# A change to a kernel

A Trainium2 kernel in raw Bass. Each change is traced through the code before it is run; then its result is given, and at the end why.

## The inputs

From the reference program:

~~~python
D_MODEL = 1024
BATCH = 1
SEQ = 256
DEPTH = 2
N_MIXERS = 4
D_FF = 2816
N_MOD = 9
EPS = 1e-6
Q_BLOCK = 128
GRID_W = 64
POOL_WINDOWS = (2, 4, 8, 16)
N_POOL = len(POOL_WINDOWS)
POOL_GROUP = D_MODEL // N_POOL
DIFF_HEADS = 8
DIFF_HEAD_DIM = D_MODEL // DIFF_HEADS // 2
DIFF_V_DIM = 2 * DIFF_HEAD_DIM
ROPE_THETA = 500000.0
ROT_DIM = DIFF_HEAD_DIM // 4
GQA_HEADS = 8
GQA_KV_HEADS = 2
GQA_HEAD_DIM = D_MODEL // GQA_HEADS
GQA_GROUP = GQA_HEADS // GQA_KV_HEADS
GQA_Q_DIM = GQA_HEADS * GQA_HEAD_DIM
GQA_KV_DIM = GQA_KV_HEADS * GQA_HEAD_DIM
AXIAL_THETA = 10000.0
AXIAL_DIM = GQA_HEAD_DIM // 2
CONV_WIDTH = 3
DEPTH_2 = 1
A_HEADS = 8
A_HEAD_DIM = 64
A_WIDTH = A_HEADS * A_HEAD_DIM
MOBA_BLOCK = 256
MOBA_TOPK = 3
MOBA_QCHUNK = 32
ROPE_THETA_2 = 10000.0
B_HEADS = 4
B_HEAD_DIM = 128
B_WIDTH = B_HEADS * B_HEAD_DIM
MLSTM_CHUNK = 64
CONV_WIDTH_2 = 4
D_FF_2 = ((8 * D_MODEL + 3 * 256 - 1) // (3 * 256)) * 256
NORM_EPS = 1e-6
IN_WIDTH = sum(IN_SIZES)
def setup_inputs(seed=0):
    out = dict(first_inputs(seed))
    for name, value in second_inputs(seed + 1).items():
        if name != "x":
            out[name + "_2"] = value
    return out
def setup_inputs(seed=0):
    import zlib
    import numpy as np
    out = dict(_drawn_inputs(seed))
    spreads = {}
    factors = {'norm_mix_g_2': 5.071,
     'b_igate_2': 200.0,
     'mlstm_norm_g_2': 23.625,
     'norm_ffn_g_2': 11.063,
     'norm_final_g_2': 21.585}
    for name, (base, spread) in spreads.items():
        noise = np.random.default_rng([zlib.crc32(name.encode()), seed]).standard_normal(out[name].shape)
        drawn = base * np.exp(spread * noise) if base else spread * noise
        out[name] = __import__('jax').numpy.asarray(drawn.astype(out[name].dtype))
    for name, factor in factors.items():
        out[name] = (out[name] * factor).astype(out[name].dtype)
    return out
~~~

## The kernel

This version passes the check below. Parts that the changes do not touch are left out, as marked.

~~~python
import math
from collections import namedtuple
from contextlib import ExitStack
import numpy as np
import concourse.bass as bass
from concourse import mybir
F32 = mybir.dt.float32
F32R = mybir.dt.float32r
ALU = mybir.AluOpType
ACT = mybir.ActivationFunctionType
AX = mybir.AxisListType
P = 128
D = 1024
S = 256
TB = S // P
KT = D // P
# ... lines 17 to 26 left out
A, B, T, M = 4, 5, 6, 7
WINDOWS = (2, 4, 8, 16)
H1, HD1 = 8, 64
ROT = HD1 // 4
HA, HDA = 8, 64
HB, HDB = 4, 128
LAM_INIT = 0.8 - 0.6 * math.exp(-0.3 * 1)
# ... lines 34 to 54 left out
    def seen(self, name):
        n = self.n.get(name, 0)
        return n if self.i is None else self.i * self.per[name] + n
# ... lines 58 to 99 left out
def build(nc, d, out):
# ... lines 101 to 105 left out
    with ctx:
# ... lines 107 to 139 left out
        C_NORM, C_C, C_MIX, C_FFN, C_CONV, C_POOL, C_FINAL = 0, 48, 56, 64, 72, 104, 112
# ... lines 141 to 167 left out
        mixed = ar.take(KT * S).rearrange("p (k s) -> p k s", k=KT)
# ... lines 169 to 171 left out
        qkv = ar.take(TB * 3 * D).rearrange("p (t n) -> p t n", t=TB)
# ... lines 173 to 178 left out
        subln = ar.take(P)
        rope1 = ar.take(32).rearrange("p (c t j) -> p c t j", c=2, t=2)
        lamrow = ar.take(256)
        lamt = ar.take(128)
# ... lines 183 to 215 left out
        lam = small[:, 0:8]
# ... lines 217 to 222 left out
        filled = {b: sem(f"filled{b}") for b in (A, B, T, M)}
        xt_done, xn_dve, xn_act = sem("xt_done"), sem("xn_dve"), sem("xn_act")
        drained = {b: sem(f"drained{b}") for b in (A, B, T, M)}
# ... lines 226 to 242 left out
        row_landed, band_landed, attn_landed, mix_landed, late_landed = (
            sem("row_landed"), sem("band_landed"), sem("attn_landed"), sem("mix_landed"), sem("late_landed"))
# ... lines 245 to 251 left out
        lam_prod, lam_exp = sem("lam_prod"), sem("lam_exp")
# ... lines 253 to 258 left out
        gated, gab_ready, pick_landed = sem("gated"), sem("gab_ready"), sem("pick_landed")
# ... lines 260 to 286 left out
        START = {"ffn0": 0, "pool": 33, "ffn1": 34, "ffn2": 67, "qkv": 100, "wo": 112, "ffn3": 116, "in": 149,
# ... lines 288 to 296 left out
        WEIGHTS_AT, ATT_T = (3, 5, 7, 9, 11, 13, 15, 16), 17
# ... lines 298 to 305 left out
        class Chain:
            def __init__(self, eng, s):
                self.eng, self.s, self.n = eng, s, 0
            def link(self, ins):
                ins.then_inc(self.s, 1)
                self.n += 1
            def wait(self):
                self.eng.wait_ge(self.s, self.n)
# ... lines 314 to 407 left out
        def _(pe):
# ... lines 409 to 414 left out
            def bank(b):
                f = n.next(b)
                if f.first:
                    pe.wait_ge(drained[b], f.at)
                return ps[:, b, :]
# ... lines 420 to 763 left out
            def diff_attention():
# ... lines 765 to 777 left out
                def turn_qk(h):
                    pe.wait_ge(roped, 2 * (h // 2 + 1))
                    o = bank(T)
                    for i, c0 in enumerate((0, D)):
                        for t in range(TB):
                            mm = pe.transpose(o[:, (2 * i + t) * P:(2 * i + t + 1) * P],
                                              qkv[:, t, c0 + h * P:c0 + (h + 1) * P], ident[:, :])
# ... lines 785 to 794 left out
                def turn_weights(h):
                    pe.wait_ge(mix_ready, 2 * h + 2)
                    o = bank(T)
                    for t in range(TB):
                        for k in range(TB):
                            mm = pe.transpose(o[:, (2 * t + k) * P:(2 * t + k + 1) * P],
# ... lines 801 to 817 stand in the diff
                    if k == 0 and c == 0:
                        sums_free(t, s)
                        pe.wait_ge(qkv_read[t], 4)
                    pe.wait_ge(nt_lo, 4 * again + 2 * k + t + 1)
# ... lines 822 to 829 left out
                for h in range(8):
                    b, half = h // 2, h % 2
                    group(b, half, 0)
                    if 2 <= h <= 5:
                        mix(h - 2)
                    turn_qk(h)
                    if h == 7:
                        pe.wait_ge(heads_normed, 8)
                        again, s = n.next("turned").at, n.next("sums").at
                        for t in range(TB):
                            pe.wait_ge(qkv_read[t], 3)
                            for q in range(4):
                                mm = pe.transpose(ps[:, 2 * t + 1, q * P:(q + 1) * P], qkv[:, t, q * P:(q + 1) * P], ident[:, :])
                            mm.then_inc(early_turned, 1)
                    group(b, half, 1)
                    scores(h)
                    if h:
                        turn_weights(h - 1)
                out_half(0, 0, 0)
# ... lines 849 to 857 stand in the diff
                for t, b in enumerate((A, B)):
                    turn_four(b, t, lambda t, q: qkv[:, t, (4 + q) * P:(5 + q) * P])
                gate_row(mod_cols(1, 5), 0, M)
                gate_row(mod_cols(1, 5), 1, T)
# ... lines 862 to 867 left out
            def second_mix():
# ... lines 869 to 896 left out
                def turn_gates():
                    pe.wait_ge(gated, 1)
# ... lines 899 to 1087 left out
        def _(act):
# ... lines 1089 to 1098 left out
            def split(k):
                for _ in range(k):
                    make_hi()
            def pass_by(*banks):
                for b in banks:
                    n.next(b)
                    if b in (A, B):
                        n.next(f"filled {b}")
            def full(b):
                pass_by(b)
                act.wait_ge(filled[b], n.seen(f"filled {b}" if b in (A, B) else b))
                return ps[:, b, :]
# ... lines 1111 to 1179 left out
            def join(g_cols, shift, splits, tail=None, silu_at=None):
                j = n.next("join").at
                squares(0)
                ahead = min(splits[0], 1)
                split(ahead)
                scaled_rows(0)
                split(splits[0] - ahead)
                if tail is not None:
                    gated_half(1, full_at(B, tail + 1))
                    second_half(0, j, g_cols, shift)
                    one_hi(0, 1)
                    x_hi(0, j)
                    split(splits[1])
                else:
                    split(splits[1])
                    second_half(0, j, g_cols, shift)
                    x_hi(0, j)
                split(splits[2])
                if silu_at is not None:
                    nc.scalar.activation(warm[:, silu_at:silu_at + 1], ident[:, 0:1], ACT.Silu)
                squares(1)
                split(splits[3])
                scaled_rows(1)
                return j
# ... lines 1204 to 1277 left out
            def blocks_head(j, g_cols, p, keep, first=1, ahead=1):
                keep(0, 0, full(A))
                split(first)
                second_half(1, j, *g_cols)
                x_hi(1, j)
                pass_by(B)
                split(ahead)
                keep(0, 1, full_at(A, p + 1))
                split(1)
                n.next(B)
# ... lines 1288 to 1318 left out
            def ffn(f, j, cols_, gated):
# ... lines 1320 to 1331 left out
                gated_half(0, full(A))
                one_hi(0, 0)
                if gated:
# ... lines 1335 to 1338 left out
                if f == 0:
                    act.wait_ge(shift_landed, 16)
                    act.wait_ge(pcols_ready, 1)
                    for k in range(KT):
                        nc.scalar.activation(mixed[:, k, :], mixed[:, k, :], ACT.Copy, scale=mod_cols(0, 3)[:, k:k + 1])\
                          .then_inc(shift_ready, 1)
                return START[f"ffn{f}"] + 29
# ... lines 1346 to 1348 left out
            def pool():
                squares(0)
                split(2)
                gated_half(1, full_at(B, START["ffn0"] + 30))
# ... lines 1353 to 1358 left out
                pass_by(A, B, T)
                row = n.next("gate")
                act.wait_ge(gate_used, 2 * row.at)
                for g in range(4):
# ... lines 1363 to 1365 left out
                    nc.scalar.activation(nth[:, 2 * g:2 * g + 2, :], mixed[:, 2 * g:2 * g + 2, :], ACT.Copy)\
                      .then_inc(pool_hi, 1)
                split(1)
            def diff_attention(j, g_cols, shift):
                def keep(b, t, o):
                    nc.scalar.activation(pair_of(t, 0), o.rearrange("p (g n) -> p g n", g=2), ACT.Copy).then_inc(drained[A], 1)
                def block(b):
# ... lines 1373 to 1376 left out
                    else:
                        e = nc.scalar.activation(qkv[:, 0, 2 * D + BLK:3 * D], o, ACT.Copy)
                    e.then_inc(qkv_read[0], 1)
                def turned_qk(h):
                    o = full(T)
                    nc.scalar.activation(qkT[:, h % 2, 0:S], o[:, 0:S], ACT.Copy, scale=HD1 ** -0.5)
                    nc.scalar.activation(qkT[:, h % 2, S:2 * S], o[:, S:2 * S], ACT.Copy).then_inc(drained[T], 1)
                def exps(h):
                    if h:
                        act.wait_ge(mix_ready, 2 * h)
                    for c, b in enumerate((A, B)):
                        act.wait_ge(top_ready, 2 * h + c + 1)
                        o = full(b)
# ... lines 1390 to 1393 left out
                            if t:
                                e.then_inc(drained[b], 1)
                def weights(h):
                    o = full(T)
# ... lines 1398 to 1415 stand in the diff
                    exps(h)
                    if h % 2 == 0:
                        block(h // 2)
                    if 1 <= h <= 4:
                        mixed(h - 1)
# ... lines 1421 to 1426 left out
                                                 ACT.Copy).then_inc(nt_hi, 1)
                    split(1)
                weights(6)
                exps(7)
# ... lines 1431 to 1437 stand in the diff
                turned_half_hi(1, 1, B)
                row = n.next("gate")
                act.wait_ge(gate_used, 2 * row.at)
                gate_row(0, M, 1.0)
                gate_row(1, T, 1.0)
            def second_mix(j, g_cols):
                def keep(b, t, o):
                    nc.scalar.activation(convin[:, b, t, :], o, ACT.Copy).then_inc(drained[A], 1)
                def pad(i, b):
                    o = full(b)
# ... lines 1448 to 1451 left out
                def convolved(first, last):
                    for i in range(first, last):
# ... lines 1454 to 1459 left out
                def others(b, dst, func=ACT.Copy):
                    act.wait_ge(w_used, START["in"] + 2 * b + 7)
                    nc.scalar.activation(dst, ps[:, 2 + (b + 1) % 2, :], func).then_inc(blk_read[1], 1)
                blocks_head(j, (g_cols, None), START["in"], keep, 0, 2)
# ... lines 1464 to 1470 left out
                pass_by(A)
                act.wait_ge(filled[A], n.seen(f"filled {A}"))
                own.link(nc.scalar.activation(r0, ps[0:4, A, S:2 * S], ACT.Abs))
                own.wait()
                own.link(nc.scalar.activation(r0, r0, ACT.Exp, scale=-1.0))
                own.wait()
# ... lines 1477 to 1490 left out
                def decays(h):
                    pass_by(T, A)
                    act.wait_ge(decay_in, h + 1)
                    nc.scalar.activation(decay, decay, ACT.Exp, scale=-1.0).then_inc(decay_out, 1)
                def head(h):
                    o = full(B)
# ... lines 1497 to 1506 left out
                def turned_pair():
                    o = full(T)
# ... lines 1509 to 1525 left out
                for h in range(HA + 1):
                    if 0 < h < HA and h % 2 == 0:
# ... lines 1528 to 1531 left out
                    if h:
                        e = h - 1
                        c, p = 2 * (e % 2), pa2[e % 2]
                        pass_by(A)
                        act.wait_ge(top_ready, 2 * H1 + e + 1)
# ... lines 1537 to 1544 left out
                        if e == HA - 1:
                            turned_half_hi(0, 1, T)
                        o = full(M)
                        nc.scalar.activation(paT, o[:, 0:3 * P], ACT.Copy).then_inc(drained[M], 1)
                        pass_by(B)
                    if h < HA:
# ... lines 1551 to 1561 left out
                pass_by(A, B)
# ... lines 1563 to 1572 left out
            pass_by(A)
            norm = scol, mod_cols(0, 0)
# ... lines 1575 to 1578 left out
            j = n.next("join").at
            ffn(0, j, norm, True)
            pool()
            norm = scol, mod_cols(0, 6)
            j = join(*norm, (0, 0, 0, 1))
            at = ffn(1, j, norm, True)
            norm = scol, mod_cols(1, 0)
            j = join(*norm, (2, 1, 1, 0), tail=at)
            at = ffn(2, j, norm, True)
            norm = scol, mod_cols(1, 3)
# ... lines 1589 to 1595 stand in the diff
            second_mix(j, norm[0])
            norm = cols[:, C_FFN:C_FFN + KT], None
            j = join(*norm, (2, 0, 1, 0), silu_at=1)
            at = ffn(4, j, norm, False)
# ... lines 1600 to 1604 left out
        def _(dve):
# ... lines 1606 to 1615 left out
            def split(k):
                for _ in range(k):
                    make_lo()
            def pass_by(*banks):
                for b in banks:
                    n.next(b)
                    if b in (A, B):
                        n.next(f"filled {b}")
            def full(b):
                pass_by(b)
                dve.wait_ge(filled[b], n.seen(f"filled {b}" if b in (A, B) else b))
                return ps[:, b, :]
# ... lines 1628 to 1631 left out
            def add_chunk(first=None, halves=(0, 1), of=None):
                c = n.next("chunk") if of is None else of
                for k in (k for h in halves for k in range(4 * h, 4 * h + 4)):
                    if first is None:
# ... lines 1636 to 1642 left out
                    if k == 0:
                        e = v.tensor_scalar(acc, src[0][:, 0, :], cact[:, 0:1], None, ALU.mult)
                    else:
                        dve.wait_ge(acc_step, c.at * KT + k)
                        e = v.scalar_tensor_tensor(acc, src[k // 4][:, k % 4, :], cact[:, k:k + 1], acc, ALU.mult, ALU.add)
                    e.then_inc(acc_step, 1)
                return c
            def keep_chunk(at):
                o = full(M)
                v.tensor_tensor(modc[:, bass.ds(at, 4)], o[:, 0:4], modb[:, bass.ds(at, 4)], ALU.add)\
                 .then_inc(drained[M], 1)
            def keep_turned(at):
                o = full(M)
                c = n.next("sum")
                v.tensor_reduce(csum, o.rearrange("p (q n) -> p q n", q=MCH // P), AX.X, ALU.add).then_inc(csum_done, 1)
                dve.wait_ge(csum_done, c.at + 1)
                v.tensor_tensor(modc[:, bass.ds(at, 4)], csum, modb[:, bass.ds(at, 4)], ALU.add)\
# ... lines 1660 to 1665 left out
            def product(j, b):
                s = n.next("silu")
                dve.wait_ge(silu_done, s.at + 1)
                v.tensor_tensor(sil[:, j, :], sil[:, j, :], ps[:, b, FFW:2 * FFW], ALU.mult).then_inc(drained[b], 1)
# ... lines 1670 to 1713 left out
            def scaled_tiles(k0, j):
                k = slice(k0, k0 + 4)
                own.link(v.scalar_tensor_tensor(scol[:, k], mod_cols(0, 1)[:, k], 1.0, norm_col(0, 0)[:, k], ALU.add, ALU.mult))
                own.wait()
# ... lines 1718 to 1846 left out
            def joined(t, last, gated=(M, B)):
# ... lines 1848 to 1850 left out
                else:
                    dve.wait_ge(w_used, last + 2)
                o = ps[:, 2 * t:2 * t + 2, :].rearrange("p b n -> p (b n)")
                if gated:
# ... lines 1855 to 1857 left out
                    v.tensor_tensor(xnt[:, t, :], o, gate[:, :], ALU.mult).then_inc(sums_read[t], 1)
                    dve.wait_ge(sums_read[t], s.at + 1)
                    v.engine_nop().then_inc(gate_used, 1)
                    v.tensor_tensor(x[:, t, :], x[:, t, :], xnt[:, t, :], ALU.add).then_inc(x_ready, 1)
                else:
                    v.tensor_tensor(x[:, t, :], x[:, t, :], o, ALU.add).then_inc(sums_read[t], 1)
# ... lines 1864 to 1866 left out
            def gained(t):
# ... lines 1868 to 1870 left out
                v.tensor_tensor(xnt[:, t, :], x[:, t, :], row, ALU.mult).then_inc(z_ready, 1)
            def normalized(t):
                v.scalar_tensor_tensor(x[:, t, :], x[:, t, :], rstd[:, t:t + 1], row, ALU.mult, ALU.mult).then_inc(x_normed, 1)
            def norm_cols(g_cols, scale):
                dve.wait_ge(drained[M], n.seen(M))
                own.link(v.scalar_tensor_tensor(scol[:, :], scale, 1.0, g_cols, ALU.add, ALU.mult))
                own.wait()
            def first_half(t, j, g_cols, shift):
                dve.wait_ge(xt_done, 4 * j + 2 * t + 1)
                for k in range(4):
                    e = v.tensor_scalar(xnt[:, t, k * P:(k + 1) * P], ps[:, 2 * t, k * P:(k + 1) * P],
                                        g_cols[:, k:k + 1], None if shift is None else shift[:, k:k + 1],
                                        ALU.mult, *(() if shift is None else (ALU.add,)))
# ... lines 1884 to 1891 left out
            def pool_join(g_cols, shift, scale, last):
                j = n.next("join").at
                norm_cols(g_cols, scale)
                v.engine_nop().then_inc(g_ready, 1)
                joined(0, last, (M, M))
                joined(1, last, (M, M))
# ... lines 1898 to 1904 left out
            def join(g_cols, shift, splits, last, gated=(M, B), scale=None, tail=False):
                j = n.next("join").at
                if scale is not None:
                    norm_cols(g_cols, scale)
                    g_cols = scol[:, :]
                v.engine_nop().then_inc(g_ready, 1)
                joined(0, last, gated)
                split(splits[0])
                n.next("rstd")
                if tail:
                    n.next(B)
                    product(1, B)
                first_half(0, j, g_cols, shift)
                if tail:
                    one_lo(0, 1)
                x_lo(0)
                split(splits[1])
                joined(1, last, gated)
                split(splits[2])
                n.next("rstd")
                return j, (g_cols, shift)
            def final_join(g_cols, last):
                j = n.next("join").at
                own.link(v.tensor_tensor(scol[:, :], g_cols, cols[:, C_FINAL:C_FINAL + KT], ALU.mult))
                own.wait()
                v.engine_nop().then_inc(g_ready, 1)
                joined(0, last)
# ... lines 1932 to 1939 left out
                x_lo(0)
                joined(1, last)
                gained(1)
# ... lines 1943 to 1954 stand in the diff
                split(1)
            def turned_half_lo(t, h, b):
                pass_by(b)
# ... lines 1958 to 1966 left out
            def scaled_band(t):
                dve.wait_ge(rstd_done, n.next("rstd").at + 1)
                v.tensor_scalar(band[:, 0:2, t, :], band[:, 0:2, t, :], rstd[:, t:t + 1], None, ALU.mult).then_inc(band_v, 1)
            def mix(g):
                o = full((A, B, T)[g]) if g < 3 else ps[:, 1, :]
                if g == 3:
                    dve.wait_ge(pool_diff, 1)
                for k in (2 * g, 2 * g + 1):
                    v.scalar_tensor_tensor(mixed[:, k, :], o[:, (k % 2) * S:(k % 2 + 1) * S], scol[:, k:k + 1], mixed[:, k, :],
                                           ALU.mult, ALU.add).then_inc(pool_mixed, 1)
                if g < 3:
                    dve.wait_ge(pool_mixed, 2 * g + 2)
                    v.engine_nop().then_inc(drained[(A, B, T)[g]], 1)
            def mixed_lo(g):
                dve.wait_ge(pool_hi, g + 1)
                v.tensor_tensor(ntl[:, 2 * g:2 * g + 2, :], mixed[:, 2 * g:2 * g + 2, :],
                                nth[:, 2 * g:2 * g + 2, :].bitcast(F32), ALU.subtract).then_inc(pool_lo, 1)
            def pool():
                joined(0, START["pool"] - 1)
# ... lines 1986 to 1994 left out
                joined(1, START["pool"] - 1)
# ... lines 1996 to 1998 left out
                mix(0)
                mix(1)
                mixed_lo(0)
                mix(2)
                mixed_lo(1)
                mix(3)
                mixed_lo(2)
                mixed_lo(3)
                pass_by(M, M)
            def diff_attention(j, cols_):
                def keep(b, t, o):
                    v.tensor_copy(qkv[:, t, 2 * D:2 * D + BLK], o).then_inc(drained[B], 1)
                def others(b):
                    dve.wait_ge(w_used, START["qkv"] + 2 * b + 7)
                    o = ps[:, 2 + (b + 1) % 2, :]
                    if b < 3:
                        e = v.tensor_copy(pair_of(1, b + 1), o.rearrange("p (g n) -> p g n", g=2))
# ... lines 2016 to 2030 stand in the diff
                own.link(v.tensor_scalar(lam[:, 5:6], lam[:, 4:5], LAM_INIT, None, ALU.subtract))
                own.wait()
                turns = n.seen(T)
                def tops(h):
                    for c, b in enumerate((A, B)):
                        o = full(b)
                        if h:
                            dve.wait_ge(drained[B], n.seen(B) - (b == B))
                        v.tensor_reduce(top[:, 2 * c:2 * c + 2], o.rearrange("p (t k) -> p t k", t=TB), AX.X,
                                        ALU.max, negate=True).then_inc(top_ready, 1)
                def weigh(h):
                    dve.wait_ge(drained[A], n.seen(A))
                    dve.wait_ge(drained[B], n.seen(B))
                    own.link(v.reciprocal(inv, total))
                    own.wait()
                    own.link(v.tensor_scalar(invl[:, 0:2], inv[:, 2:4], lam[:, 5:6], None, ALU.mult))
                    own.wait()
                    if h:
                        dve.wait_ge(filled[T], turns + WEIGHTS_AT[h - 1])
                    for t in range(TB):
                        own.link(v.tensor_scalar(av[:, t, :], pr[:, 0, t, :], inv[:, t:t + 1], None, ALU.mult))
                    own.wait()
                    for t in range(TB):
                        v.scalar_tensor_tensor(av[:, t, :], pr[:, 1, t, :], invl[:, t:t + 1], av[:, t, :],
                                               ALU.mult, ALU.add).then_inc(mix_ready, 1)
                def normed_head(h):
                    dve.wait_ge(heads_rstd, h + 1)
                    for t in range(TB):
                        o = qkv[:, t, h * P:(h + 1) * P]
                        v.scalar_tensor_tensor(o, o, hss[:, 8 * t + h:8 * t + h + 1], subln, ALU.mult, ALU.mult)\
# ... lines 2061 to 2072 left out
                            dve.wait_ge(nt_hi, n.next("turned half").at + 1)
                            v.tensor_tensor(ntl[:, 0:4, t * P:(t + 1) * P],
                                            ps[:, 2 * t + 1, :].rearrange("p (k s) -> p k s", k=4),
                                            nth[:, 0:4, t * P:(t + 1) * P].bitcast(F32), ALU.subtract).then_inc(nt_lo, 1)
# ... lines 2077 to 2083 stand in the diff
            def second_mix(j, cols_):
                def keep(b, t, o):
                    v.tensor_copy(convin[:, b, t, :], o).then_inc(drained[B], 1)
                def others(b, dst):
                    dve.wait_ge(w_used, START["in"] + 2 * b + 7)
                    v.tensor_copy(dst, ps[:, 2 + (b + 1) % 2, :]).then_inc(blk_read[1], 1)
                p = START["in"]
                pass_by(A)
                dve.wait_ge(rstd_done, n.seen("rstd"))
                split(1)
                first_half(1, j, *cols_)
# ... lines 2095 to 2097 left out
                keep(1, 0, full(B))
                split(3)
                n.next(A)
                o = full(M)
                dve.wait_ge(mix_landed, 16 * 4)
                v.tensor_tensor(gz, o[:, 0:16].rearrange("p (t g) -> p t g", t=TB),
                                gbias.unsqueeze(1).to_broadcast([P, TB, 8]), ALU.add).then_inc(gated, 1)
# ... lines 2105 to 2108 left out
                own.link(v.memset(vbx[:, :, :, P:P + 1], 1.0))
                own.wait()
                there = []
                for b in (T, A):
                    pass_by(b)
                    there.append((b, n.seen(b)))
                def convolve(first, last):
                    for i in range(first, last):
# ... lines 2117 to 2119 left out
                        for tap in range(4):
                            g = cols[:, C_CONV + 8 * tap + k:C_CONV + 8 * tap + k + 1]
                            src = pads[k][:, tap:tap + S]
                            if tap == 0:
                                own.link(v.tensor_scalar(qkc[:, k, :], src, g, None, ALU.mult))
                                own.wait()
                            elif tap < 3:
                                own.link(v.scalar_tensor_tensor(qkc[:, k, :], src, g, qkc[:, k, :], ALU.mult, ALU.add))
                                own.wait()
                            else:
                                v.scalar_tensor_tensor(qkc[:, k, :], src, g, qkc[:, k, :], ALU.mult, ALU.add)\
                                 .then_inc(conv_sum, 1)
                convolve(0, 2)
                keep(1, 1, full_at(B, p + 3))
                split(1)
                for b in (T, B):
                    pass_by(b)
# ... lines 2137 to 2142 left out
                o = full(A)
                i_row, f_row = o[0:4, 0:S], o[0:4, S:2 * S]
                dve.wait_ge(rows_act, 1)
                own.link(v.tensor_scalar(r1, f_row, 0.0, None, ALU.min))
                own.wait()
                own.link(v.tensor_tensor(r1, r1, r0, ALU.subtract))
                own.wait()
                own.link(v.tensor_tensor_scan(r2, ones[0:4, 0:1].to_broadcast([4, S]), r1, 0.0, ALU.mult, ALU.add))
                own.wait()
                own.link(v.tensor_tensor(r3, i_row, r2, ALU.subtract))
                own.wait()
                v.engine_nop().then_inc(drained[A], 1)
                own.link(v.tensor_tensor_scan(r0, r3, r3, 0.0, ALU.max, ALU.max))
                own.wait()
                own.link(v.tensor_tensor(r1, r2, r0, ALU.add))
                own.wait()
# ... lines 2159 to 2170 left out
                def decays(h):
                    o = full(T)
                    if h:
                        own.wait()
# ... lines 2175 to 2182 left out
                def decayed(h):
# ... lines 2184 to 2188 left out
                    own.wait()
                    v.engine_nop().then_inc(drained[A], 1)
                    v.engine_nop().then_inc(sc_ready, 1)
                def denominators(h):
                    pass_by(B)
# ... lines 2194 to 2196 left out
                    own.link(v.tensor_tensor(total[:, 0:2], total[:, 0:2], agate[:, 1, :, h], ALU.max))
                    own.wait()
# ... lines 2199 to 2218 left out
                def branch_gains():
                    for t in range(TB):
                        dve.wait_ge(blk_read[t], 5)
                    own.link(v.tensor_tensor(obt, obt, norm_b.unsqueeze(1).to_broadcast([P, TB, 512]), ALU.mult))
                    own.wait()
                def masked(h):
# ... lines 2225 to 2227 left out
                    o = full(A)
                    diag = o.rearrange("p (a b k) -> p a b k", a=2, b=2)[:, :, 0, :]
                    own.link(v.tensor_tensor(diag, diag, mask_q.unsqueeze(1).to_broadcast([P, 2, P]), ALU.add))
                    own.wait()
                    own.link(v.tensor_reduce(top[:, c:c + 1], o[:, 0:P], AX.X, ALU.max, negate=True))
                    v.tensor_reduce(top[:, c + 1:c + 2], o[:, P:3 * P], AX.X, ALU.max, negate=True)\
                     .then_inc(top_ready, 1)
                def weighted(h, a):
                    c = 2 * (h % 2)
                    dve.wait_ge(drained[A], a)
                    own.link(v.reciprocal(inv[:, c:c + 2], total[:, c:c + 2]))
                    own.wait()
                    n.next(M)
                    o = full(B)
                    for t in range(TB):
                        e2 = v.tensor_scalar(qkva[:, t, h * 64:(h + 1) * 64], o[:, t * 64:(t + 1) * 64],
                                             inv[:, c + t:c + t + 1], None, ALU.mult)
                    e2.then_inc(drained[B], 1)
                def branch_norm():
                    dve.wait_ge(heads_rstd, H1 + 1)
                    for t in range(TB):
                        own.link(v.tensor_tensor(hb[:, :, t, :], hb[:, :, t, :],
                                                 hss[:, 4 * t:4 * t + 4].unsqueeze(2).to_broadcast([P, HB, P]), ALU.mult))
                    own.wait()
                    for t in range(TB):
                        e = v.tensor_tensor(hb[:, :, t, :], hb[:, :, t, :], obt[:, t, :].rearrange("p (h n) -> p h n", h=HB), ALU.mult)
                        if t:
                            e.then_inc(y_done, 1)
                for h in range(HA):
                    if h == 0:
                        denominators(3)
# ... lines 2259 to 2265 stand in the diff
                        branch_norm()
# ... lines 2267 to 2273 stand in the diff
                def gated_branch(t):
                    s = n.next(f"sums {t}")
                    if t == 0:
                        dve.wait_ge(sums_done, s.at + 1)
                    else:
                        dve.wait_ge(w_used, START["in"] + 25)
                    for c in range(2):
                        sig = gab[:, t, 2 * BLK:3 * BLK] if c == 0 else gab2[:, t, :]
                        own.link(v.tensor_tensor(xnt[:, t, c * BLK:(c + 1) * BLK], ps[:, 2 * t + c, :], sig, ALU.mult))
                    own.wait()
                    v.engine_nop().then_inc(sums_read[t], 1)
                def merge(c, t):
                    b = (A, B)[c]
                    sig = gab[:, t, c * BLK:(c + 1) * BLK]
                    o = full_at(b, START["in"] + 24 + c) if t else full(b)
                    own.link(v.tensor_tensor(sig, o, sig, ALU.mult))
                    own.wait()
                    v.engine_nop().then_inc(drained[b], 1)
                    own.link(v.tensor_tensor(xnt[:, t, c * BLK:(c + 1) * BLK], xnt[:, t, c * BLK:(c + 1) * BLK],
                                             sig, ALU.add))
                    if c:
                        own.wait()
# ... lines 2296 to 2316 left out
            o = full(A)
# ... lines 2318 to 2326 left out
            def normed(layer, j):
                return {"g_cols": norm_col(layer, j), "shift": mod_cols(layer, 3 * j), "scale": mod_cols(layer, 3 * j + 1)}
            j, norm = n.next("join").at, (scol[:, :], mod_cols(0, 0))
            ffn(0, j, norm, True)
            pool()
            j, norm = pool_join(**normed(0, 2), last=START["ffn1"] - 1)
# ... lines 2333 to 2341 stand in the diff
            j, norm = join(cols[:, C_FFN:C_FFN + KT], None, splits=(1, 1, 0), last=START["ffn4"] - 1, gated=None)
            ffn(4, j, norm, False)
            for t in range(TB):
                joined(t, START["end"] - 1, None)
# ... lines 2346 to 2351 left out
                v.scalar_tensor_tensor(xnt[:, t, :], x[:, t, :], rstd[:, t:t + 1], row, ALU.mult, ALU.mult)\
                 .then_inc(y_ready, 1)
        @block.gpsimd
        def _(pool):
# ... lines 2356 to 2390 left out
            def rms_of(t, turn=True, two_norms=False):
                r = n.next("rstd").at
                pool.wait_ge(sq_done, r + 1)
                g.tensor_scalar(ss[:, t:t + 1], ss[:, t:t + 1], 1.0 / D, EPS, ALU.mult, ALU.add)\
                 .then_inc(rstd_v, 1)
                pool.wait_ge(rstd_v, r + 1)
                if two_norms:
                    pool.wait_ge(zq_done, t + 1)
                    g.tensor_scalar(ssg[:, t:t + 1], ss[:, t:t + 1], EPS, ssg[:, t:t + 1], ALU.mult, ALU.add)\
# ... lines 2400 to 2405 left out
                if turn:
                    pool.wait_ge(rstd_done, r + 1)
                    g.tensor_scalar(rdiag[:, t * P:(t + 1) * P], ident[:, :], rstd[:, t:t + 1], None, ALU.mult)\
# ... lines 2409 to 2414 left out
            def head_rms(sums, k):
                own.link(g.tensor_scalar(sums, sums, 1.0 / P, EPS, ALU.mult, ALU.add))
                own.wait()
                g.tensor_tensor(sums, sums, power[:, 0:1].to_broadcast([P, k]), ALU.pow).then_inc(heads_rstd, 1)
            def rope(x1, x2, cos, sin, tmp):
                own.wait()
                g.tensor_tensor(tmp[0], x1, cos, ALU.mult)
                g.tensor_tensor(tmp[1], x2, sin, ALU.mult)
                g.tensor_tensor(tmp[2], x2, cos, ALU.mult)
                own.link(g.tensor_tensor(tmp[3], x1, sin, ALU.mult))
                own.wait()
                g.tensor_tensor(x1, tmp[0], tmp[1], ALU.subtract)
                own.link(g.tensor_tensor(x2, tmp[2], tmp[3], ALU.add))
            def skip(k=1, **kw):
                for name, b in (("a", A), ("b", B), ("t", T), ("m", M)):
                    n.n[b] = n.n.get(b, 0) + kw.get(name, 0) * k
            def banks_of(f, gated=True):
                skip(a=11, b=11 + gated - (f == 0), t=14 - (f == 0),
                     m=2 * (f == 0) + len(MOD_STEP[f]) + sum(bool(m[f]) for m in (MOD_HEAD, MOD_TURN, MOD_NINTH, MOD_LAST)) + (2 * TURNS if MOD_LOOP[f] else 0)
                     + gated)
            def join(two_norms=False):
                rms(turn=False, two_norms=two_norms)
# ... lines 2437 to 2451 left out
            skip(a=1, m=6)
# ... lines 2453 to 2461 left out
            pool.dma_start(mixed.rearrange("p k s -> p (k s)"), broadcast(d["bsum"], KT * S)).then_inc(shift_landed, 16)
            load_chunk(*MOD_LAST[0], behind=1)
            pool.wait_ge(drained[M], n.seen(M) + 4)
            g.tensor_tensor(pcol, mod_cols(0, 5), cols[:, C_POOL:C_POOL + KT], ALU.mult).then_inc(pcol_ready, 1)
# ... lines 2466 to 2469 left out
            skip(a=1, b=1, t=1, m=3)
            join()
# ... lines 2472 to 2477 left out
            pool.dma_start(subln, broadcast(d["diff_subln_g"], P)).then_inc(attn_landed, 16)
            pool.dma_start(rope1.rearrange("p c t j -> p (c t j)"), d["rope1"]).then_inc(attn_landed, 16)
            pool.dma_start(lamrow, broadcast(d["diff_lambda"].rearrange("a j -> (a j)"), 256)).then_inc(attn_landed, 16)
            load_chunk(*MOD_HEAD[2])
            join()
            load_chunks(2)
            banks_of(2)
            join()
            pool.wait_ge(attn_landed, 48)
            half = ROT // 2
            def rope_heads(t, f):
                heads = qkv[:, t, 0:2 * D].rearrange("p (i f h j) -> p i f h j", i=2, f=4, j=HD1)[:, :, f]
                shape = [P, 2, 4, half]
                c, s = (rope1[:, e, t, :].unsqueeze(1).unsqueeze(1).to_broadcast(shape) for e in range(2))
                tmp = [xn[:, 64 * e:64 * (e + 1)].rearrange("p (i h j) -> p i h j", i=2, j=half) for e in range(4)]
# ... lines 2493 to 2500 stand in the diff
                pool.wait_ge(drained[A], n.seen(A))
                pool.wait_ge(nt_lo, 14 + 2 * t)
                rope_heads(t, 0)
# ... lines 2504 to 2506 left out
            outs = n.seen(M)
            rope_pair(0, 1)
            rope_pair(1, 1)
            rms_of_head(0, outs + 1)
            rope_pair(0, 2)
            rms_of_head(1, outs + 2)
            rope_pair(1, 2)
            rms_of_head(2, outs + 3)
# ... lines 2515 to 2523 stand in the diff
            banks_of(3)
            pool.wait_ge(drained[M], n.seen(M) - 1)
            pool.dma_start(row, broadcast(d["final_g"], D)).then_inc(row_landed, 16)
            pool.dma_start(mask_q, d["mask_q"]).then_inc(mask_landed, 16)
# ... lines 2528 to 2533 left out
            join(two_norms=True)
            skip(b=3)
# ... lines 2536 to 2538 left out
            for i in range(2):
                for t in range(TB):
# ... lines 2541 to 2543 left out
                    c, s = (rope2[:, e, t, :].unsqueeze(1).to_broadcast([P, HA, half]) for e in range(2))
                    rope(heads[:, :, 0:half], heads[:, :, half:HDA], c, s, rope_tmp)
                    own.wait()
# ... lines 2547 to 2549 left out
            skip(b=HB)
            pool.wait_ge(drained[B], n.seen(B))
            head_rms(hss[:, 0:2 * HB], 2 * HB)
            join()
# ... lines 2554 to 2568 left out
~~~

## The check

Each version is built for the chip and then run in the instruction-level simulator with its race detector on. The run must end, and the outputs must be finite and agree with the reference within bounds. A version can fail by a data race, a semaphore race, a deadlock, NaN or inf, wrong values, a read of memory that it has not written, or a refusal by the build. The simulator fills memory that was never written with NaN and refuses most reads of bytes that still belong to an earlier tile.

## Change 1, to the kernel above

~~~diff
--- before.py
+++ after.py
@@ -801,17 +801,17 @@
                                               av[:, t, k * P:(k + 1) * P], ident[:, :])
                     mm.then_inc(filled[T], 1)
                     turned_as[h] = n.seen(T)
-                def mix(h):
+                def mix(h, b=M):
                     pe.wait_ge(drained[T], turned_as[h])
                     if h >= 4:
                         for t in range(TB):
                             pe.wait_ge(qkv_read[t], 4)
-                    o = bank(M)
+                    o = bank(b)
                     for t in range(TB):
                         for k in range(TB):
                             mm = pe.matmul(o[:, t * P:(t + 1) * P], avT_of[h][:, t, k, :],
                                            qkv[:, k, 2 * D + h * P:2 * D + (h + 1) * P], start=(k == 0), stop=(k == 1))
-                    mm.then_inc(filled[M], 1)
+                    mm.then_inc(filled[b], 1)
                 def out_half(c, k, t, qs=range(4)):
                     if (c, k) not in wo:
                         wo[c, k] = views()
@@ -849,9 +849,9 @@
                 mix(4)
                 out_half(1, 0, 0, (0, 1))
                 mix(5)
+                turn_weights(7)
                 out_half(1, 0, 0, (2, 3))
-                turn_weights(7)
-                mix(6)
+                mix(6, A)
                 mix(7)
                 out_half(0, 0, 1)
                 pe.wait_ge(heads_normed, 16)
@@ -1398,18 +1398,19 @@
                     if h == 4:
                         act.wait_ge(gate_used, 2 * n.seen("gate"))
                     nc.scalar.activation(avT_of[h].rearrange("p t k q -> p (t k q)"), o, ACT.Copy).then_inc(drained[T], 1)
-                def mixed(h):
-                    o = full(M)
+                def mixed(h, b=M):
+                    o = full(b)
                     nc.scalar.activation(qkv[:, :, h * P:(h + 1) * P], o[:, 0:S].rearrange("p (t n) -> p t n", t=TB), ACT.Copy)
                     for t in range(TB):
                         e = nc.scalar.activation(o[:, S + t * P:S + (t + 1) * P], o[:, t * P:(t + 1) * P],
                                                  ACT.Square, accum_out=hss[:, 8 * t + h:8 * t + h + 1])
-                    e.then_inc(drained[M], 1)
+                    e.then_inc(drained[b], 1)
                 blocks_head(j, (g_cols, shift), START["qkv"], keep)
                 act.wait_ge(lam_prod, 1)
                 nc.scalar.activation(lam[:, 2:4], lam[:, 0:2], ACT.Exp).then_inc(lam_exp, 1)
-                split(2)
+                split(1)
                 turned_qk(0)
+                split(1)
                 for h in range(7):
                     if h:
                         weights(h - 1)
@@ -1431,7 +1432,7 @@
                 mixed(4)
                 mixed(5)
                 weights(7)
-                mixed(6)
+                mixed(6, A)
                 mixed(7)
                 split(1)
                 turned_half_hi(0, 1, A)
@@ -1589,7 +1590,7 @@
             j = join(*norm, (2, 1, 1, 0), tail=at)
             diff_attention(j, *norm)
             norm = scol, mod_cols(1, 6)
-            j = join(*norm, (2, 0, 1, 0), silu_at=0)
+            j = join(*norm, (1, 0, 1, 1), silu_at=0)
             at = ffn(3, j, norm, True)
             norm = scol, None
             j = final_join(norm[0], at)
@@ -1943,12 +1944,14 @@
                 split(1)
                 n.next("rstd")
                 return j, (scol[:, :], None)
-            def blocks_head(j, cols_, p, keep):
+            def blocks_head(j, cols_, p, keep, ahead=None):
                 pass_by(A)
                 first_half(1, j, *cols_)
                 split(1)
                 x_lo(1)
                 keep(1, 0, full(B))
+                if ahead is not None:
+                    ahead()
                 split(2)
                 n.next(A)
                 keep(1, 1, full_at(B, p + 3))
@@ -2016,15 +2019,16 @@
                     else:
                         e = v.tensor_copy(qkv[:, 1, 2 * D + BLK:3 * D], o)
                     e.then_inc(qkv_read[1], 1)
-                blocks_head(j, cols_, START["qkv"], keep)
-                dve.wait_ge(attn_landed, 16 * 3)
-                l4 = lamrow.rearrange("p (a b j) -> p a b j", a=2, b=2)
-                own.link(v.tensor_tensor(lamt.rearrange("p (a j) -> p a j", a=2), l4[:, :, 0, :], l4[:, :, 1, :],
-                                         ALU.mult))
-                own.wait()
-                v.tensor_reduce(lam[:, 0:2], lamt.rearrange("p (a j) -> p a j", a=2), AX.X, ALU.add)\
-                 .then_inc(lam_prod, 1)
-                own.link(v.tensor_scalar(subln, subln, 1.0 - LAM_INIT, None, ALU.mult))
+                def lam_sums():
+                    dve.wait_ge(attn_landed, 16 * 3)
+                    l4 = lamrow.rearrange("p (a b j) -> p a b j", a=2, b=2)
+                    own.link(v.tensor_tensor(lamt.rearrange("p (a j) -> p a j", a=2), l4[:, :, 0, :], l4[:, :, 1, :],
+                                             ALU.mult))
+                    own.wait()
+                    v.tensor_reduce(lam[:, 0:2], lamt.rearrange("p (a j) -> p a j", a=2), AX.X, ALU.add)\
+                     .then_inc(lam_prod, 1)
+                    own.link(v.tensor_scalar(subln, subln, 1.0 - LAM_INIT, None, ALU.mult))
+                blocks_head(j, cols_, START["qkv"], keep, lam_sums)
                 dve.wait_ge(lam_exp, 1)
                 own.link(v.tensor_tensor(lam[:, 4:5], lam[:, 3:4], lam[:, 2:3], ALU.subtract))
                 own.wait()
@@ -2077,7 +2081,8 @@
                 for h in range(4, 8):
                     normed_head(h)
                 n.n[T] = turns + ATT_T
-                n.n[M] = n.seen(M) + H1 + 1
+                n.n[M] = n.seen(M) + H1
+                pass_by(A)
                 turned_half_lo(0, 1, A)
                 turned_half_lo(1, 1, B)
                 split(1)
@@ -2259,7 +2264,8 @@
                     masked(h)
                     if h == 0:
                         branch_gains()
-                    split(1)
+                    if h < HA - 1:
+                        split(1)
                     if h:
                         weighted(h - 1, n.seen(A) - 1)
                     if h == 3:
@@ -2267,7 +2273,7 @@
                 turned_half_lo(0, 1, T)
                 weighted(HA - 1, n.seen(A))
                 turned_half_lo(1, 1, A)
-                split(1)
+                split(2)
                 turned_half_lo(0, 0, M)
                 turned_half_lo(1, 0, B)
                 dve.wait_ge(gab_ready, 1)
@@ -2333,9 +2339,9 @@
             ffn(1, j, norm, True)
             j, norm = join(**normed(1, 0), splits=(2, 1, 1), last=START["ffn2"] - 1, tail=True)
             ffn(2, j, norm, True)
-            j, norm = join(**normed(1, 1), splits=(2, 1, 1), last=START["qkv"] - 1, tail=True)
+            j, norm = join(**normed(1, 1), splits=(2, 0, 2), last=START["qkv"] - 1, tail=True)
             diff_attention(j, norm)
-            j, norm = join(**normed(1, 2), splits=(1, 1, 0), last=START["ffn3"] - 1, gated=(M, T))
+            j, norm = join(**normed(1, 2), splits=(0, 0, 2), last=START["ffn3"] - 1, gated=(M, T))
             ffn(3, j, norm, True)
             j, norm = final_join(cols[:, C_MIX:C_MIX + KT], START["in"] - 1)
             second_mix(j, norm)
@@ -2493,8 +2499,8 @@
                 rope(heads[:, :, :, 0:half], heads[:, :, :, half:ROT], c, s, tmp)
                 own.wait()
                 pool_signal(roped)
-            def rms_of_head(h, outs):
-                pool.wait_ge(drained[M], outs)
+            def rms_of_head(h, outs, b=M):
+                pool.wait_ge(drained[b], outs)
                 head_rms(hss[:, h:h + 9:8], 2)
             for t in range(TB):
                 skip(a=1, b=1)
@@ -2515,9 +2521,11 @@
             rope_pair(0, 3)
             rms_of_head(3, outs + 4)
             rope_pair(1, 3)
-            for h in range(4, 8):
+            for h in range(4, 6):
                 rms_of_head(h, outs + h + 1)
-            skip(a=H1 + 1, b=H1 + 1, t=ATT_T, m=H1 + 1)
+            rms_of_head(6, n.seen(A) + H1 + 1, A)
+            rms_of_head(7, outs + H1 - 1)
+            skip(a=H1 + 2, b=H1 + 1, t=ATT_T, m=H1)
             join()
             pool.wait_ge(nt_lo, 20)
             load_chunks(3)
~~~

### Trace

1. The hunks in order.
 - PE `mix(h, b=M)`: target bank and `filled[b]`.
 - PE tail: `turn_weights(7)` moves before `out_half(1, 0, 0, (2, 3))`, and head 6 mixes into A.
 - ACT `mixed(h, b=M)`: reads, squares into and drains bank b; one `split` moves behind `turned_qk(0)`.
 - ACT tail: `mixed(6, A)`.
 - ACT join before ffn3: (2,0,1,0) becomes (1,0,1,1).
 - DVE `blocks_head`: optional callback `ahead`.
 - DVE `lam_sums`: the lambda block becomes that callback.
 - DVE counters: M advances by H1, and A by one `pass_by(A)`.
 - DVE `second_mix`: the split of h = 7 moves behind `turned_half_lo(1, 1, A)`.
 - DVE joins: (2,1,1) to (2,0,2), and (1,1,0) to (0,0,2).
 - Pool: `rms_of_head` gets a bank, waits are renumbered, and the skip is a=H1+2, m=H1.

2. Bank M counts. The old uses after `outs` are 8 mixes plus one gate row, 9 = H1+1. The new uses are mixes 0 to 5, mix 7 and the gate row, 8 = H1. DVE writes `n.seen(M) + H1` and Pool skips `m=H1`. ACT counts through `full(b)` and PE through `bank(b)`, so both follow the argument. All four agree.

3. Bank A counts. The uses are 8 scores, mix 6 and one `turn_four(A)`, 10 = H1+2. Pool skips a=H1+2. DVE does 8 `full(A)` in `tops`, then `pass_by(A)`, then `turned_half_lo(0, 1, A)`: 10. ACT does 8 in `exps`, `mixed(6, A)`, then `turned_half_hi`: 10. The second counter `filled A` also advances, because `pass_by` does `n.next(f"filled {b}")`, and PE gives the matching `mm.then_inc(filled[b], 1)`. No engine is left one short.

4. Is bank A free when head 6 arrives? `o = bank(b)` waits `drained[A]` for the 8 score uses. The eighth increment comes from `exps(7)`, at `if t: e.then_inc(drained[b],1)`. That exp follows `act.wait_ge(top_ready, 2 * h + c + 1)`, so the `v.tensor_reduce` read of A is finished too. The PE write is behind both readers. `turn_four(A)` in turn needs the drain given by `mixed(6, A)`. The two engines never share the bank unordered, which matters because the Trainium skill's PSUM page reports a collision for two engines on the same bank and quadrant.

5. Accumulation in A: each column range takes k=0 with `start` and k=1 with `stop`, and t=0 closes before t=1 opens. The PSUM page says that a first matmul clears the bits of the bank, not the data. The finished t=0 columns therefore keep their values. ACT writes fp32 squares to columns 256 to 511 of a 512-column bank, inside it and legal for that engine.

6. Pool thresholds. At `rms_of_head(6, n.seen(A) + H1 + 1, A)` the counter still stands before the skip. With base a, scores drain to a+8 and head 6 to a+9, which equals the wait. Head 7 is the seventh M mix, and `outs + H1 - 1` is outs+7. Can a later A drain satisfy the wait early? The next A use is `turn_four`, after `pe.wait_ge(heads_normed, 16)`, which needs `heads_rstd` 8 from Pool itself. A false pass is impossible. `hss` of head 6 is written before that drain on ACT, since the increment hangs on the last Square.

7. Order across PE and ACT at the tail. PE: mix 4, out half, mix 5, turn_weights 7, out half, mix 6 (A), mix 7. ACT: mixed 4, mixed 5, weights 7, mixed 6, mixed 7. Each ACT wait has its producer earlier in PE order. T order keeps position 16 for turn_weights 7, so `WEIGHTS_AT` stays true. `turned_as[7]` is set before mix 7 reads it.

8. Does the earlier weights(7) overwrite something that `out_half(1, 0, 0, (2, 3))` still reads? It writes `avT_of[7]`. The old order put that out half before the T fill. The definition of `avT_of` is left out; the printed wait `gate_used` at h == 4 suggests a reuse of the gate row, not of the operands of the out half. No printed line shows an overlap.

9. `lam_sums`. It waits `attn_landed` 48, raised by three DMAs that Pool issues before `load_chunks(2)`, far earlier. `own.link` and `own.wait` keep the same-engine dependence of `lamt`. `lam_prod` comes earlier, `lam_exp` is still waited for after `blocks_head`, and the `subln` link is covered by a later `own.wait()`. ACT waits `lam_prod` after its own head, and DVE reaches it after `keep(1, 0, full(B))`, with no wait on ACT's exp between. No cycle.

10. Does the moved ACT split starve `turn_qk(0)`? From weight 101, ACT makes 4 in the join, 3 in its head and 1: through index 108. Before turn_qk(0) PE runs `group(0, 0, 0)`; four head weights precede it, so index 104 is needed. DVE's printed lo splits before `tops(0)` are 4 + 1 + 2 = 7, below 8. The postponed hi comes after `turned_qk(0)`, which needs nothing from it.

11. The joins. DVE sums: 4 and 4, then 2 and 2; ACT 3 and 3. `joined(1)` needs only the previous stage's weights, by `w_used, last + 2`. The third ACT hi before ffn3 now follows `squares(1)`, fed by `joined(1)`, and DVE makes its two lo parts after `joined(1)`. Neither waits in a ring. For the tail join, two lo parts stand before `joined(1)` instead of three; `joined(0)` already required all ffn2 weights for t=0. The PE lines there are left out, so a need for the third cannot be read.

12. `second_mix`: 7 splits in the loop then 2, against 8 then 1. The sum agrees. The delayed lo part stands behind waits on T, B and A; whether PE wants it before those transposes lies in omitted lines.

13. Weighing: all counters that the bank move touches agree on the four engines. The remaining doubt is in unseen lines, the layout of `avT_of` and PE's need for the delayed split, and no printed line turns either into a fault. The riskiest new access is the head 6 matmul into A, closed by `pe.wait_ge(drained[b], f.at)` after `exps(7)`. The forecast is that the version passes.

Verdict before the run: it passes the check (chance of passing: 77 in 100).

### Result

The version passed the check. It also gave the right result on a Trainium2 chip.

## Why change 1 passed

A near version deadlocked:

~~~text
DeadlockException: Deadlock detected!
simulate(): machine quiescent with 22 timeline(s) still parked — deadlock:
  core 0 I-10786: parked on SemWait { wait: SyncWait { sync_type: semaphore, id: 116, ant_name: Some("drained7"), wait_mode: sem_ge_imm, wait_value: Some(51), wait_reg: None }, receive_overhead_ns: 35 }
  core 0 I-10960: parked on SemWait { wait: SyncWait { sync_type: semaphore, id: 104, ant_name: Some("w_lo"), wait_mode: sem_ge_reg, wait_value: None, wait_reg: Some("SP_tmp_552") }, receive_overhead_ns: 0 }
[cut]
~~~

From that version to this one:

~~~diff
--- before.py
+++ after.py
@@ -2500,6 +2500,6 @@
                 own.wait()
                 pool_signal(roped)
-            def rms_of_head(h, outs):
-                pool.wait_ge(drained[M], outs)
+            def rms_of_head(h, outs, b=M):
+                pool.wait_ge(drained[b], outs)
                 head_rms(hss[:, h:h + 9:8], 2)
             for t in range(TB):
@@ -2522,7 +2522,9 @@
             rms_of_head(3, outs + 4)
             rope_pair(1, 3)
-            for h in range(4, 8):
+            for h in range(4, 6):
                 rms_of_head(h, outs + h + 1)
-            skip(a=H1 + 1, b=H1 + 1, t=ATT_T, m=H1 + 1)
+            rms_of_head(6, n.seen(A) + H1 + 1, A)
+            rms_of_head(7, outs + H1 - 1)
+            skip(a=H1 + 2, b=H1 + 1, t=ATT_T, m=H1)
             join()
             pool.wait_ge(nt_lo, 20)
~~~

The easiest place to break is Pool's wait per head. Head 6 now drains A, so M gets seven drains from heads (0 to 5 and 7), and its eighth is the gate row.

PE reaches that row only after `pe.wait_ge(heads_normed, 16)`, which needs the statistics Pool makes for all eight heads. Pool must therefore not wait for an eighth M drain before it has made those statistics. `rms_of_head(7, outs + H1 - 1)` asks for outs+7, and `rms_of_head(6, n.seen(A) + H1 + 1, A)` takes head 6 from A, the ninth drain there after eight scores.

The near version kept `for h in range(4, 8)` with `outs + h + 1`. Head 6 asked for outs+7, which head 7's drain meets, but head 7 asked for outs+8, the gate row's drain. The message shows `drained7`, which is bank M, parked at 51. That is likely this wait with outs 43, since the message names no engine. The `w_lo` wait is likely a consequence. The rule, that a wait must not need a drain issued behind its own result, comes from the code; the message shows the stall.

The trace in hindsight. Step 6 decided it, with the right counts and the reason that PE's next use of A stands behind `heads_normed`; step 2 gives M's total.

Step 10 is false in "4 + 1 + 2 = 7, below 8": `blocks_head` on DVE also ends with a printed `split(1)` after `keep(1, 1, full_at(B, p + 3))`, so the count is 4 + 1 + 2 + 1 = 8. The outcome does not rest on it.

Step 8 on `avT_of`, step 10's starting index, step 11 on what `joined(0)` required and step 12 on PE's need rested on left-out lines or guesses. The pass, in the simulator and on the chip, settles that those doubts caused no failure in these runs.

To carry over. When one use of a PSUM bank moves to another bank, recount every engine's drain waits on both banks. Check that no wait has come to mean a later drain that itself depends on the waiter's result.
